# A change to a kernel

A Trainium2 kernel in raw Bass. Each change is traced through the code before it is run; then its result is given, and at the end why.

## The inputs

From the reference program:

~~~python
D_MODEL = 1024
BATCH = 1
SEQ = 128
DEPTH = 4
DEC_BATCH = 1
DEC_SEQ = 512
PAST_LEN = 128
GRID_W = 64
N_MIXERS = 3
N_HEADS = 16
N_KV_HEADS = 4
HEAD_DIM = D_MODEL // N_HEADS
Q_PER_KV = N_HEADS // N_KV_HEADS
QKV_DIM = (N_HEADS + 2 * N_KV_HEADS) * HEAD_DIM
WINDOW = 128
BLOCK = 128
ROPE_THETA = 10000.0
POOL_WINDOWS = (2, 4, 8, 16)
N_POOL_GROUPS = 4
POOL_GROUP_DIM = D_MODEL // N_POOL_GROUPS
N_FFT_GROUPS = 4
FFT_GROUP_DIM = D_MODEL // N_FFT_GROUPS
D_FF = ((8 * D_MODEL // 3 + 127) // 128) * 128
CONV_W = 3
EPS = 1e-6
NEG_INF = -1e30
N_ATTN_LAYERS = (DEPTH + 2) // 3
N_POOL_LAYERS = (DEPTH + 1) // 3
N_FFT_LAYERS = DEPTH // 3
kernel_name = 'hybrid_diffusion_prefix_trunk_step'
_drawn_inputs = setup_inputs
def setup_inputs(seed: int = 0) -> dict:
    key = jax.random.key(seed)
    ks = jax.random.split(key, 24)
    def nrm(k, shape, scale=1.0):
        return jax.random.normal(k, shape, jnp.float32) * scale
    cache_shape = (DEC_BATCH, N_ATTN_LAYERS, PAST_LEN, N_KV_HEADS, HEAD_DIM)
    return {
        'x_prompt': nrm(ks[0], (BATCH, SEQ, D_MODEL)),
        'x_sample': nrm(ks[1], (DEC_BATCH, DEC_SEQ, D_MODEL)),
        'cache_k': nrm(ks[2], cache_shape),
        'cache_v': nrm(ks[3], cache_shape),
        'c': nrm(ks[4], (DEC_BATCH, D_MODEL)),
        'c_ctx': nrm(ks[5], (D_MODEL,)),
        'norm_mix': 1.0 + nrm(ks[6], (DEPTH, D_MODEL), 0.1),
        'norm_ffn': 1.0 + nrm(ks[7], (DEPTH, D_MODEL), 0.1),
        'ada_w': nrm(ks[8], (DEPTH, D_MODEL, 6 * D_MODEL), 0.5 * D_MODEL ** -0.5),
        'ada_b': nrm(ks[9], (DEPTH, 6 * D_MODEL), 0.02),
        'attn_w_qkv': nrm(ks[10], (N_ATTN_LAYERS, D_MODEL, QKV_DIM), D_MODEL ** -0.5),
        'attn_q_norm': 1.0 + nrm(ks[11], (N_ATTN_LAYERS, HEAD_DIM), 0.1),
        'attn_k_norm': 1.0 + nrm(ks[12], (N_ATTN_LAYERS, HEAD_DIM), 0.1),
        'attn_sink': nrm(ks[13], (N_ATTN_LAYERS, N_HEADS)),
        'attn_w_o': nrm(ks[14], (N_ATTN_LAYERS, N_HEADS * HEAD_DIM, D_MODEL), (N_HEADS * HEAD_DIM) ** -0.5),
        'pool_w': nrm(ks[15], (N_POOL_LAYERS, N_POOL_GROUPS, POOL_GROUP_DIM, POOL_GROUP_DIM), POOL_GROUP_DIM ** -0.5),
        'pool_scale': 1.0 + nrm(ks[16], (N_POOL_LAYERS, D_MODEL), 0.1),
        'fnet_w': nrm(ks[17], (N_FFT_LAYERS, D_MODEL, D_MODEL), D_MODEL ** -0.5),
        'ffn_w_in': nrm(ks[18], (DEPTH, D_MODEL, 2 * D_FF), D_MODEL ** -0.5),
        'ffn_conv_w': nrm(ks[19], (DEPTH, CONV_W, 2 * D_FF), CONV_W ** -0.5),
        'ffn_conv_b': nrm(ks[20], (DEPTH, 2 * D_FF), 0.02),
        'ffn_w_out': nrm(ks[21], (DEPTH, D_FF, D_MODEL), D_FF ** -0.5),
    }
def setup_inputs(seed=0):
    import zlib
    import numpy as np
    out = dict(_drawn_inputs(seed))
    spreads = {}
    factors = {'cache_k': 3.174, 'attn_q_norm': 8.0, 'attn_sink': 8.0, 'ffn_conv_b': 5.079}
    for name, (base, spread) in spreads.items():
        noise = np.random.default_rng([zlib.crc32(name.encode()), seed]).standard_normal(out[name].shape)
        drawn = base * np.exp(spread * noise) if base else spread * noise
        out[name] = __import__('jax').numpy.asarray(drawn.astype(out[name].dtype))
    for name, factor in factors.items():
        out[name] = (out[name] * factor).astype(out[name].dtype)
    return out
~~~

## The kernel

This version passes the check below. Parts that the changes do not touch are left out, as marked.

~~~python
from contextlib import ExitStack
import numpy as np
import concourse.bass as bass
from concourse import mybir
F32 = mybir.dt.float32
F32R = mybir.dt.float32r
ALU = mybir.AluOpType
ACT = mybir.ActivationFunctionType
P = 128
D = 1024
KT = D // P
LAT, CTX = 512, 128
LAT0, CTX0 = 1, 514
NT = 644
NH = NT // 2
DEPTH = 4
KINDS = ("attn", "pool", "fnet", "attn")
HD = 64
NHEADS = 16
# ... lines 20 to 25 left out
EPS = 1e-6
# ... lines 27 to 29 left out
POOL_SPAN = [(max(P * b - REACH, 0), min(P * (b + 1) + REACH, LAT)) for b in range(LAT // P)]
POOL_AT = (0, P + REACH, P + REACH, 2 * P + 3 * REACH, 3 * P + 4 * REACH)
POOL_COLS = 4 * P + 4 * REACH
MIX_UNITS = {"attn": 20, "pool": 0, "fnet": 8}
FFN_UNITS = 2 * (2 * HALF + KT)
FIRST_CHUNKS = 2 * D // AW
COND_COLS = 62
ROW_COLS = 32
# ... lines 38 to 44 stand in the diff
        self.eng, self.sem, self.n, self.off = eng, sem, 0, 0
    def link(self, ins):
        self.n += 1
# ... lines 48 to 54 left out
def build(nc, t):
    with ExitStack() as ctx:
        def sb(name, shape, dt=F32, stack=None):
            return (stack or ctx).enter_context(nc.sbuf_tensor(name, shape, dt))
        def sem(name):
            return ctx.enter_context(nc.semaphore(name))
# ... lines 61 to 70 left out
        ada_bias = sb("ada_bias", [P, DEPTH, 48, 2])
        gains = sb("gains", [P, DEPTH, 2, KT, 2])
        gain_now = sb("gain_now", [P, KT, 2])
# ... lines 74 to 83 stand in the diff
        pick = sb("pick", [P, ROW_COLS])
# ... lines 85 to 90 stand in the diff
            sq = [sb(f"sq{s}", [P, NT], F32, a) for s in range(2)]
            sq_sum = sb("sq_sum", [P, NT], F32, a)
# ... lines 93 to 107 left out
        with ExitStack() as a:
            qkv = sb("qkv", [P, 12, NT], F32, a)
            v_tok = sb("v_tok", [P, 5, 256], F32, a)
            ck = sb("ck", [P, 2, P], F32, a)
            cv = sb("cv", [P, 256], F32, a)
            rope_cos = sb("rope_cos", [P, LAT], F32, a)
            rope_sin = sb("rope_sin", [P, LAT], F32, a)
            band = sb("band", [P, 512], F32, a)
            swapped = sb("swapped", [P, LAT], F32, a)
            prob = [sb(f"prob{s}", [P, 2, 516], F32, a) for s in range(2)]
# ... lines 118 to 139 left out
        ps = ctx.enter_context(nc.psum_tensor("ps", [P, 8, 512], F32))
        INV_LAT, INV_CTX = 4, 5
        SUMS = slice(256, 266)
        ADA_APART = ps[:, 6, 0:AW], ps[:, 7, 0:CT * ROW_COLS]
        ADA_SHARED = ps[:, 7, 0:AW], ps[:, 7, AW:AW + CT * ROW_COLS]
        Q0, K0, V0 = 4, 2, 0
        const_in = sem("const_in")
# ... lines 147 to 151 left out
        unit_done = sem("unit_done")
        taken = [sem(f"taken{s}") for s in range(2)]
        setup_done = sem("setup_done")
# ... lines 155 to 157 left out
        heads_summed = sem("heads_summed")
        inv_made = sem("inv_made")
# ... lines 160 to 165 stand in the diff
        conv_init = sem("conv_init")
        rms_made = sem("rms_made")
# ... lines 168 to 183 left out
        qk_ready = sem("qk_ready")
        v_turned = sem("v_turned")
        v_ready = sem("v_ready")
        s_done = sem("s_done")
# ... lines 188 to 194 stand in the diff
        o_done = sem("o_done")
        oh_made = sem("oh_made")
# ... lines 197 to 212 left out
        def wait_taken(eng, u):
            eng.wait_ge(taken[u % 2], u // 2 + 1)
        def sq_base(layer, second):
            return SQ0[layer] + (KT + (10 if KINDS[layer] == "attn" else 0) if second else 0)
# ... lines 217 to 223 stand in the diff
            return KINDS[layer] in ("pool", "fnet") and not second
        def halves(ap):
            return ap.rearrange("p (a b) -> p a b", a=2)
        def z_product(s):
            return ps[:].rearrange("p b n -> p (b n)")[:, (4 + 2 * s) * 512:(4 + 2 * s) * 512 + 5 * P]
        def product(s):
            return ps[:, 2 * s:2 * s + 2, 0:NH]
        units = []
        for layer, kind in enumerate(KINDS):
# ... lines 233 to 236 left out
            elif kind == "fnet":
# ... lines 238 to 241 left out
        assert len(units) == UNIT0[DEPTH]
        COND_CONSTS = ((cond_act, "cond"), (pick, "pick"))
        CONSTS = ((ada_bias, "ada_bias"), (gains, "gains"), (pool_scale, "pool_scale"),
                  (two_heads, "two_heads"), (ident, "ident"), (conv, "conv"),
# ... lines 246 to 252 stand in the diff
        BLOCKS = ((1, 2, 3), (0, 1, 2, 3), (0, 1, 2, 3), (0, 1, 3), (1,))
        WORK = [(nb, tile) for nb in range(5) for tile in range(KT)]
# ... lines 255 to 257 left out
        def out_bank(layer, w):
            return ps[:, 6 + (w % 2 if layer else 0), 0:P]
        block = ctx.enter_context(nc.Block())
        @block.sync
        def _(sp):
# ... lines 263 to 287 left out
            for dst, src in CONSTS:
                sp.dma_start(dst[:], t[src]).then_inc(const_in, 16)
# ... lines 290 to 295 left out
            for layer, kind in enumerate(KINDS):
                u0 = UNIT0[layer]
                if layer and kind != "pool":
                    load_units(u0, 2)
                    sp.wait_ge(unit_done, u0)
# ... lines 301 to 308 left out
                for n in range(MIX_UNITS[kind]):
# ... lines 310 to 313 left out
                    if kind == "attn" and n == 13:
                        sp.wait_ge(qk_ready, 10 * (a + 1))
                        sp.wait_ge(qkv_out, 12 * (a + 1))
                        sp.dma_start(t["new_k"][a], qkv[:, K0:K0 + 2, CTX0:CTX0 + CTX]).then_inc(out_sent, 16)
                        sp.dma_start(t["new_v"][a], qkv[:, V0:V0 + 2, CTX0:CTX0 + CTX]).then_inc(out_sent, 16)
# ... lines 319 to 324 left out
                for half in range(2):
# ... lines 326 to 348 left out
                    if half and layer + 1 < DEPTH and KINDS[layer + 1] == "pool":
                        sp.wait_ge(ada_mm, NCH * (layer + 2))
                        sp.dma_start(ada_w[0][:], t["w_pool"]).then_inc(w_pool_in, 16)
            for o in range(KT):
                wait_taken(sp, UNIT0[DEPTH] - KT + o)
                sp.dma_start(t["y"][:, o, :], x[:, o, :]).then_inc(out_sent, 16)
            sp.wait_ge(out_sent, 16 * (4 + KT))
        @block.gpsimd
# ... lines 357 to 362 stand in the diff
            for s in range(2):
                pool.memset(u_pad[s][:], 0.0).then_inc(setup_done, 1)
            pool.memset(rstd[:], 1.0).then_inc(setup_done, 1)
            for hx in (h_hi, h_lo):
                for a0, n in PADS:
                    pool.memset(hx[:, :, a0:a0 + n].bitcast(F32), 0.0).then_inc(setup_done, 1)
            for layer in range(DEPTH):
                for second in (False, True):
# ... lines 371 to 374 left out
                            pool.wait_ge(sq_added, (KT - 1) * m + kk - 1)
                        pool.tensor_tensor(sq_sum[:], sq_sum[:], sq[kk % 2][:], ALU.add).then_inc(sq_added, 1)
# ... lines 377 to 383 stand in the diff
                            end = KEYS[nb][1] if nb == 4 else 512
                            head = 8 * (tile // 4) + tile % 4
                            if w - w0 >= 3:
# ... lines 387 to 394 stand in the diff
                pe.wait_ge(lo_made, u + 1)
                if prior is None or not isinstance(prior, int) or prior > 0:
                    pe.wait_ge(taken[par], prior)
                for kk in range(k):
# ... lines 399 to 403 left out
                    for n, (w, b) in enumerate(((w_hi, b_hi), (w_hi, b_lo), (w_lo, b_hi))):
                        for hf in range(2):
                            mm = pe.matmul(ps[:, 2 * par + hf, 0:NH], w[par][:, kk, :],
                                           b[:, hf * NH:(hf + 1) * NH],
                                           start=(kk == 0 and n == 0), stop=(kk == k - 1 and n == 2))
                mm.then_inc(unit_done, 1)
# ... lines 410 to 413 left out
            def unit_pair(u, layer, second):
                def tile(s, kk):
                    if kk == 0:
                        pe.wait_ge(lo_made, u + s + 1)
                        if u:
                            wait_taken(pe, u - 2 + s)
                    pe.wait_ge(hl_made, low_base(layer, second) + kk + 1)
                    for n, (w, b) in enumerate(((w_hi, h_hi), (w_hi, h_lo), (w_lo, h_hi))):
                        for hf in range(2):
                            mm = pe.matmul(ps[:, 2 * s + hf, 0:NH], w[s][:, kk, :],
                                           b[:, kk, hf * NH:(hf + 1) * NH],
                                           start=(kk == 0 and n == 0), stop=(kk == KT - 1 and n == 2))
                    if kk == KT - 1:
                        mm.then_inc(unit_done, 1)
# ... lines 428 to 437 left out
            def block_sums(src, sel, cols):
                for tb in range(5):
                    at = TOKEN_BLOCKS[tb]
                    c0 = SUMS.start + 2 * tb
                    mm = pe.matmul(ps[:, INV_CTX, c0:c0 + cols], src[:, at:at + P], sel, start=True, stop=True)
                return mm
            def turn_back(r):
                pe.wait_ge(inv_made, r + 1)
                for tb in range(5):
                    out = ps[:, INV_LAT, tb * P:(tb + 1) * P] if tb < 4 else ps[:, INV_CTX, 0:P]
                    mm = pe.transpose(out, inv_wide[:, tb, :], ident[:])
                mm.then_inc(inv_turned, 1)
            def sum_squares(layer, second):
# ... lines 451 to 454 left out
                if second and KINDS[layer] == "attn":
                    pe.wait_ge(ol_made, 40 * (layer // 3 + 1))
                block_sums(sq_sum, ones[:], 1).then_inc(sum_done, 1)
            def sum_heads(layer, i):
                a = layer // 3
# ... lines 460 to 466 stand in the diff
            def chunk_turn(c):
                return c // 2 if c < 2 else c // 2 - (FIRST_CHUNKS - 2) // 2
            def ada_multiply(batch, b, par, turn, out=ADA_APART):
# ... lines 470 to 479 left out
                for r in range(2):
                    for j in range(4):
                        mm = pe.matmul(out[0][32 * j:32 * j + 32, :],
# ... lines 483 to 485 left out
                mm.then_inc(ada_mm, 1)
            def ada_turn(batch, out=ADA_APART):
                pe.wait_ge(ada_row, batch + 1)
                for n in range(CT):
                    mm = pe.matmul(out[1][:, n * ROW_COLS:(n + 1) * ROW_COLS], ada_rows[:, n * P:(n + 1) * P],
                                   pick[:], start=True, stop=True)
                mm.then_inc(ada_col, 1)
            pe.wait_ge(setup_done, N_SETUP)
# ... lines 494 to 498 left out
            pe.wait_ge(const_in, 16 * len(CONSTS))
            for layer, kind in enumerate(KINDS):
                u0 = UNIT0[layer]
# ... lines 502 to 504 left out
                if kind == "attn":
                    a = layer // 3
                    unit_pair(u0, layer, False)
# ... lines 508 to 526 stand in the diff
                    def scores(w):
                        nb, tile = WORK[w - w0]
# ... lines 529 to 534 stand in the diff
                            q = qkv[rows, Q0 + tile, TOKEN_BLOCKS[nb]:TOKEN_BLOCKS[nb] + P]
                            out = ps[:, 2 * (w % 2) + hd, :]
                            lo, hi = KEYS[nb]
                            first = TOKEN_BLOCKS[nb] + lo - P
                            mm = pe.matmul(out[:, lo:hi], q, qkv[rows, K0 + ga, first:first + hi - lo],
                                           start=True, stop=True)
                            if nb < 4:
                                mm = pe.matmul(out[:, 384:512], q, ck[rows, ga, :], start=True, stop=True)
                            mm.then_inc(s_done, 1)
                    def turn(w):
                        nb, _ = WORK[w - w0]
# ... lines 546 to 552 stand in the diff
                                mm = pe.transpose(ps[:, 4 + hd, b * P:(b + 1) * P],
                                                  prob[w % 3][:, hd, b * P:(b + 1) * P], ident[:])
                            mm.then_inc(t_done, 1)
                    def values(w):
                        nb, tile = WORK[w - w0]
                        ga = tile // 4
                        if w - w0 >= 2 or (w > w0 and layer == 0):
                            pe.wait_ge(ol_made, w - 1 if layer else w)
                        pe.wait_ge(pt_made, 2 * w + 2)
                        for b in BLOCKS[nb]:
                            for hd in range(2):
                                kv = slice(HD * (2 * ga + hd), HD * (2 * ga + hd + 1))
                                v = cv[:, kv] if b == 3 else v_tok[:, nb - 1 + b, kv]
                                mm = pe.matmul(out_bank(layer, w)[HD * hd:HD * hd + HD, :], v,
                                               probT[w % 2][hd][:, b * P:(b + 1) * P],
                                               start=(b == BLOCKS[nb][0]), stop=(b == BLOCKS[nb][-1]))
                        mm.then_inc(o_done, 1)
                    scores(w0)
# ... lines 571 to 576 stand in the diff
                            turn(w - 1)
                        c = chunk_of_work(layer, w)
# ... lines 579 to 583 left out
                    for n in range(12, 20):
                        unit(u0 + n, n % 2, KT, h_tiles, None, (u0 + n) // 2)
                elif kind == "pool":
                    def group_product(n):
# ... lines 588 to 593 left out
                        for tb in range(5):
                            at = TOKEN_BLOCKS[tb]
                            for kk in range(2):
                                mm = pe.matmul(ps[:, 4 + 2 * par + tb // 4, (tb % 4) * P:(tb % 4 + 1) * P],
                                               h_whole[:, 2 * g + kk, at:at + P], ada_w[0][:, n, kk * P:(kk + 1) * P],
                                               start=(kk == 0), stop=(kk == 1))
                        mm.then_inc(z_done, 1)
                    def pooling(n):
# ... lines 602 to 604 left out
                        if n < 2:
                            wait_taken(pe, u0 - 2 + n)
                        else:
                            pe.wait_ge(pool_taken, n - 1)
                        for tb in range(5):
                            t0, t1 = POOL_SPAN[tb] if tb < 4 else (0, CTX)
                            mm = pe.matmul(ps[:, 2 * par + tb // 4, t0:t1], z[par][:, tb * P:(tb + 1) * P],
                                           pool_tab[:, g, POOL_AT[tb]:POOL_AT[tb] + t1 - t0],
                                           start=(tb in (0, 4)), stop=(tb in (3, 4)), skip_group_check=True)
                        mm.then_inc(pool_done, 1)
# ... lines 615 to 619 left out
                else:
                    pe.wait_ge(tabl_made, 2)
                    for g in range(4):
                        for tb in range(5):
# ... lines 624 to 628 left out
                            elif g:
                                if tb == 0:
                                    pe.wait_ge(fth_made, 7 * (g - 1) + 5)
                                else:
                                    pe.wait_ge(ftl_made, 6 * (g - 1) + tb + 1)
# ... lines 634 to 639 left out
                            mm.then_inc(ft_mm, 1)
# ... lines 641 to 644 left out
                        for c in range(2):
# ... lines 646 to 661 left out
                            mm.then_inc(ft_mm, 1)
# ... lines 663 to 702 left out
        def _(act):
# ... lines 704 to 711 left out
            def square_free(layer, second, kk):
# ... lines 713 to 718 left out
                elif m:
                    act.wait_ge(sq_added, (KT - 1) * m)
                    if second and KINDS[layer] == "attn":
                        act.wait_ge(heads_summed, 10 * (layer // 3 + 1))
# ... lines 723 to 734 left out
            def root(i, done, used, scale, cols):
                act.wait_ge(done, used)
                if i:
                    act.wait_ge(inv_made, i)
# ... lines 739 to 744 stand in the diff
                for kk in tiles:
                    if kk == 0:
                        act.wait_ge(gain_made, m + 1)
                        act.activation(h_hi[:, :, SH0:NT], mods[layer % 2][:, shift:shift + KT, :], ACT.Copy)
                    for at, n, cnd in STREAMS:
                        op = act.activation(h_hi[:, kk, at:at + n], x[:, kk, at:at + n], ACT.Identity,
                                            scale=gain_now[:, kk, cnd:cnd + 1])
# ... lines 752 to 757 left out
            def shifted(layer, tiles):
                md = mods[layer % 2]
                for kk in tiles:
                    act.wait_ge(xn_made, KT * (layer - 1) + kk + 1)
                    for at, n, cnd in STREAMS:
                        dst = h_whole if KINDS[layer] == "pool" else h_hi
                        op = act.activation(dst[:, kk, at:at + n], xn[kk % 2][:, at:at + n], ACT.Identity,
                                            bias=md[:, kk, cnd:cnd + 1])
# ... lines 766 to 771 left out
            act.wait_ge(setup_done, N_SETUP)
# ... lines 773 to 777 left out
            act.wait_ge(const_in, 16 * len(CONSTS))
            for layer, kind in enumerate(KINDS):
                u0 = UNIT0[layer]
                norm(layer, False, 1 if layer and not explicit(layer, False) else 0)
                if kind == "attn":
# ... lines 783 to 790 stand in the diff
                            act.wait_ge(heads_summed, 10 * a + i - 1)
                        elif i >= 0 and layer:
                            act.wait_ge(sq_added, (KT - 1) * (2 * layer + 1))
                        for at, nn, cnd in JOINED:
                            src, bias = scaled[n % 2][:, at:at + nn], scaled[n % 2][:, SH0 + cnd:SH0 + cnd + 1]
                            if i >= 0:
                                op = act.activation(sq[i % 2][:, at:at + nn], src, ACT.Square, bias=bias)
                                if cnd:
# ... lines 799 to 808 stand in the diff
                        for hd in range(2):
# ... lines 810 to 816 stand in the diff
                        b0, b1 = BLOCKS[nb][0] * P, (BLOCKS[nb][-1] + 1) * P
                        if w - w0 >= 2:
                            act.wait_ge(o_done, w - 1)
                        for hd in range(2):
                            act.wait_ge(t_done, 2 * w + hd + 1)
                            act.activation(probT[w % 2][hd][:, b0:b1], ps[:, 4 + hd, b0:b1],
                                           ACT.Copy).then_inc(pt_made, 1)
                    def out_hi(w):
                        nb, tile = WORK[w - w0]
# ... lines 826 to 848 left out
                if kind == "fnet":
# ... lines 850 to 852 left out
                    for g in range(4):
                        for tb in range(5):
                            act.wait_ge(ft_mm, 7 * g + tb + 1)
# ... lines 856 to 864 left out
                if kind != "pool":
                    for n in range(KT):
                        if n == KT - 1:
                            act.wait_ge(unit_done, u0 + MIX_UNITS[kind])
# ... lines 869 to 927 left out
        def _(dve):
# ... lines 929 to 936 left out
            def ada_copy(batch, end, out=ADA_APART):
                dve.wait_ge(ada_mm, end)
# ... lines 939 to 948 left out
            def invert(r, cols):
                dve.wait_ge(rms_made, r + 1)
                if r:
                    dve.wait_ge(inv_turned, r)
                dve.reciprocal(inv_rms[:, :, 0:cols], rms[:, :, 0:cols]).then_inc(inv_small, 1)
                dve.wait_ge(inv_small, r + 1)
                dve.tensor_copy(inv_wide[:].rearrange("p b (c n) -> p b c n", c=cols),
                                inv_rms[:, :, 0:cols].unsqueeze(3).broadcast_to((P, 5, cols, P // cols))
                                ).then_inc(inv_made, 1)
            def gain(layer, second):
# ... lines 959 to 962 left out
                dve.scalar_tensor_tensor(gain_now[:], md[:, sc:sc + KT, :], 1.0,
                                         gains[:, layer, int(second), :, :], ALU.add, ALU.mult).then_inc(gain_made, 1)
# ... lines 965 to 981 left out
            def norm(layer, second, first=0):
# ... lines 983 to 993 left out
                dve.tensor_copy(rstd[:, CTX0:CTX0 + CTX], ps[:, INV_CTX, 0:CTX]).then_inc(rstd_made, 1)
# ... lines 995 to 1018 left out
            def rescale(u, par):
                dve.wait_ge(unit_done, u + 1)
                dve.tensor_tensor(halves(scaled[par][:]), product(par), halves(rstd[:]),
                                  ALU.mult).then_inc(taken[par], 1)
            def update(u, par, o, gate):
                dve.wait_ge(unit_done, u + 1)
                for at, n, bank, col, cnd in ((1, NH - 1, 0, 1, 0), (NH, LAT + 1 - NH, 1, 0, 0),
                                              (CTX0, CTX, 1, CTX0 - NH, 1)):
                    if isinstance(o, int):
                        xt, gt = x[:, o, at:at + n], gate[:, o, cnd:cnd + 1]
                    else:
                        xt = x[:, bass.ds(o, 1), at:at + n].rearrange("p a n -> p (a n)")
                        gt = gate[:, bass.ds(o, 1), cnd]
                    op = dve.scalar_tensor_tensor(xt, ps[:, 2 * par + bank, col:col + n], gt, xt,
                                                  ALU.mult, ALU.add)
# ... lines 1034 to 1040 stand in the diff
            ada_add(0, 0, 0, FIRST_CHUNKS)
            for layer, kind in enumerate(KINDS):
                u0 = UNIT0[layer]
# ... lines 1044 to 1057 left out
                if kind == "attn":
                    a = layer // 3
                    r0 = RMS0[layer] + 1
                    dve.wait_ge(stage_in, 16 * STAGE_IN[layer])
                    def rotate(i):
                        n = K0 + i
# ... lines 1064 to 1096 stand in the diff
                        ga, r = tile // 4, tile % 4
                        lo, hi = KEYS[nb]
                        hi = 512 if nb < 4 else hi
                        if w - w0 >= 3:
                            dve.wait_ge(t_done, 2 * (w - 2))
                        for hd in range(2):
                            dve.wait_ge(s_done, 2 * w + hd + 1)
                            st = stat[:, w % 2, hd, :]
                            own.link(dve.tensor_tensor_reduce(
                                out=prob[w % 3][:, hd, lo:hi], in0=ps[:, 2 * (w % 2) + hd, lo:hi],
# ... lines 1107 to 1113 stand in the diff
                        lo, hi = KEYS[nb]
                        hi = 512 if nb < 4 else hi
                        dve.wait_ge(exp_made, 2 * w + 2)
                        st = stat[:, w % 2, :, :]
                        own.link(dve.reciprocal(st[:, :, 5:6], st[:, :, 2:3]))
                        for hd in range(2):
                            dve.tensor_scalar(prob[w % 3][:, hd, lo:hi], prob[w % 3][:, hd, lo:hi],
                                              st[:, hd, 5:6], None, ALU.mult).then_inc(p_ready, 1)
                    def out_lo(w):
                        nb, tile = WORK[w - w0]
                        cols = slice(TOKEN_BLOCKS[nb], TOKEN_BLOCKS[nb] + P)
                        dve.wait_ge(oh_made, w + 1)
                        dve.tensor_tensor(h_lo[:, tile, cols], out_bank(layer, w),
                                          h_hi[:, tile, cols].bitcast(F32), ALU.subtract).then_inc(ol_made, 1)
# ... lines 1128 to 1133 stand in the diff
                            out_lo(w - 3)
                        if layer == 0 and w == 35:
# ... lines 1136 to 1147 left out
                else:
                    if kind == "fnet":
                        for g in range(4):
                            for tb in range(4):
                                dve.wait_ge(fth_made, 7 * g + tb + 1)
                                dve.tensor_tensor(ab_lo[:, tb, :], ps[:, 4 + tb % 4, :],
                                                  ab_hi[:, tb, :].bitcast(F32), ALU.subtract).then_inc(ftl_made, 1)
# ... lines 1155 to 1186 left out
                def up_step(u, par, v, pair, tile, k_next, batch=None):
# ... lines 1188 to 1194 left out
                    dve.scalar_tensor_tensor(conv_out[par][:], u_pad[par][:, 2:NT + 2], cw(2), conv_out[par][:],
                                             ALU.mult, ALU.add).then_inc(conv_done, 1)
                    if par == 1:
# ... lines 1198 to 1200 left out
                        dve.tensor_tensor(prod[:], gate_act[:], conv_out[1][:], ALU.mult).then_inc(prod_made, 1)
# ... lines 1202 to 1240 left out
def shape_constants():
# ... lines 1242 to 1254 left out
    for g, w in enumerate(WINDOWS):
        for n, blocks in ((LAT, (0, 1, 3)), (CTX, (4,))):
            src, dst = np.arange(n)[:, None], np.arange(n)[None]
            first, end = np.clip(dst - w // 2, 0, n), np.clip(dst + w - w // 2, 0, n)
# ... lines 1259 to 1282 left out
def lay_out(i):
    def token_columns(lat, ctx_rows):
        out = np.zeros((P, KT, NT), np.float32)
        for rows, at in ((lat, LAT0), (ctx_rows, CTX0)):
# ... lines 1287 to 1302 left out
    heads = [8 * (tl // 4) + 4 * hd + tl % 4 for tl in range(KT) for hd in range(2)]
    qcols = np.concatenate([np.arange(HD * h, HD * h + HD) for h in heads])
    cols = np.concatenate([np.arange(D + 256, D + 512), np.arange(D, D + 256), qcols])
    pairs = [n for j in range(FT) for n in (j, FT + j)]
# ... lines 1307 to 1313 stand in the diff
        "cond": cond,
        "ada_w": i["ada_w"].reshape(DEPTH, KT, P, NCH, AW).transpose(0, 3, 2, 1, 4).reshape(-1, P, KT * AW),
        "ada_bias": twice(column(i["ada_b"])),
        "gains": twice(np.stack([column(i["norm_mix"]), column(i["norm_ffn"])], 2)),
# ... lines 1318 to 1347 left out
~~~

## The check

Each version is built for the chip and then run in the instruction-level simulator with its race detector on. The run must end, and the outputs must be finite and agree with the reference within bounds. A version can fail by a data race, a semaphore race, a deadlock, NaN or inf, wrong values, a read of memory that it has not written, or a refusal by the build. The simulator fills memory that was never written with NaN and refuses most reads of bytes that still belong to an earlier tile.

## Change 1, to the kernel above

~~~diff
--- before.py
+++ after.py
@@ -38,7 +38,7 @@
 SH0 = NT - 2
 UNIT0 = [sum(MIX_UNITS[k] + FFN_UNITS for k in KINDS[:i]) for i in range(DEPTH + 1)]
 SQ0 = [sum(2 * KT + (10 if k == "attn" else 0) for k in KINDS[:i]) for i in range(DEPTH)]
-RMS0 = [sum(2 + (10 if k == "attn" else 0) for k in KINDS[:i]) for i in range(DEPTH)]
+RMS0 = [sum(2 + (2 if k == "attn" else 0) for k in KINDS[:i]) for i in range(DEPTH)]
 STREAMS = ((LAT0, LAT, 0), (CTX0, CTX, 1))
 class Chain:
     def __init__(self, eng, sem):
@@ -74,10 +74,9 @@
         pool_scale = sb("pool_scale", [P, KT, 2])
         pool_gate = sb("pool_gate", [P, KT, 2])
         conv = sb("conv", [P, DEPTH * 2 * FT, 4])
-        head_gain = sb("head_gain", [P, 2, 2])
+        head_gain = sb("head_gain", [P, 2, 3])
         sink = sb("sink", [P, 2, NHEADS])
         neg_sink = sb("neg_sink", [P, 2, NHEADS])
-        sink_col = sb("sink_col", [P, 2, NHEADS])
         ones = sb("ones", [P, 1])
         two_heads = sb("two_heads", [P, 2])
         ident = sb("ident", [P, P])
@@ -85,6 +84,10 @@
         eps = sb("eps", [P, 1])
         u_pad = [sb(f"u_pad{s}", [P, NT + 2]) for s in range(2)]
         rstd = sb("rstd", [P, NT])
+        q_rms = sb("q_rms", [P, KT, 5, 2])
+        q_scale = sb("q_scale", [P, KT, 5, 2])
+        neg_scale = sb("neg_scale", [P, KT, 5, 2])
+        eps_wide = sb("eps_wide", [P, 1])
         rms = sb("rms", [P, 5, 2])
         inv_rms = sb("inv_rms", [P, 5, 2])
         with ExitStack() as a:
@@ -160,6 +163,10 @@
         inv_small = sem("inv_small")
         inv_turned = sem("inv_turned")
         qk_normed = sem("qk_normed")
+        q_root = sem("q_root")
+        q_inv = sem("q_inv")
+        q_scaled = sem("q_scaled")
+        rope_made = sem("rope_made")
         gain_made = sem("gain_made")
         qkv_out = sem("qkv_out")
         u_padded = sem("u_padded")
@@ -188,7 +195,6 @@
         max_made = sem("max_made")
         exp_made = sem("exp_made")
         p_ready = sem("p_ready")
-        sink_scaled = sem("sink_scaled")
         sink_put = sem("sink_put")
         t_done = sem("t_done")
         pt_made = sem("pt_made")
@@ -217,7 +223,7 @@
         def low_base(layer, second):
             return KT * (2 * layer + second - (layer > 1 or (layer == 1 and second)))
         def rms_base(layer, second):
-            return RMS0[layer] + (1 + (10 if KINDS[layer] == "attn" else 0) if second else 0)
+            return RMS0[layer] + (1 + (2 if KINDS[layer] == "attn" else 0) if second else 0)
         def last_update(layer, second, kk):
             return UNIT0[layer] + (MIX_UNITS[KINDS[layer]] if second else 0) - KT + kk
         def explicit(layer, second):
@@ -246,7 +252,7 @@
                   (head_gain, "head_gain"), (sink, "sink"))
         JOINED = ((LAT0, CTX0 - LAT0, 0), (CTX0, CTX, 1))
         PADS = ((0, LAT0), (LAT0 + LAT, 1), (CTX0 + CTX, NT - CTX0 - CTX))
-        N_SETUP = 5 + 2 * len(PADS)
+        N_SETUP = 6 + 2 * len(PADS)
         STAGE_IN = (5, 5, 5, 10)
         TOKEN_BLOCKS = [LAT0 + P * n for n in range(LAT // P)] + [CTX0]
         KEYS = ((128, 384), (0, 384), (0, 384), (0, 256), (128, 256))
@@ -357,6 +363,7 @@
         def _(pool):
             pool.memset(ones[:], 1.0).then_inc(setup_done, 1)
             pool.memset(eps[:], EPS).then_inc(setup_done, 1)
+            pool.memset(eps_wide[:], EPS * HD).then_inc(setup_done, 1)
             pool.sem_inc(conv_done, 2)
             pool.sem_inc(prod_made, 1)
             pool.sem_inc(fl_made, 1)
@@ -377,7 +384,8 @@
                     if KINDS[layer] == "attn" and not second:
                         a = layer // 3
                         w0 = 40 * a
-                        pool.wait_ge(sink_scaled, 1)
+                        if layer == 0:
+                            pool.wait_ge(const_in, 16 * len(CONSTS))
                         pool.wait_ge(qkv_out, 12 * (a + 1))
                         for w in range(w0, w0 + 40):
                             nb, tile = WORK[w - w0]
@@ -387,8 +395,10 @@
                                 pool.wait_ge(exp_made, 2 * (w - 2))
                             if nb == 4:
                                 pool.wait_ge(t_done, 2 * (w - 2))
-                            pool.tensor_copy(prob[w % 3][:, :, end:end + 1].rearrange("p h c -> p (h c)"),
-                                             sink_col[:, a, head:head + 5:4]).then_inc(sink_put, 1)
+                            pool.wait_ge(q_root, KT * a + tile + 1)
+                            pool.tensor_tensor(prob[w % 3][:, :, end:end + 1].rearrange("p h c -> p (h c)"),
+                                               sink[:, a, head:head + 5:4], q_rms[:, tile, nb, :],
+                                               ALU.mult).then_inc(sink_put, 1)
         @block.tensor
         def _(pe):
             def unit(u, par, k, rhs, ready=None, prior=None, middle=None):
@@ -460,7 +470,9 @@
                 pe.wait_ge(sq_made, SQ0[layer] + KT + i + 1)
                 pe.wait_ge(rstd_made, 2 * layer + 1)
                 if i:
-                    pe.wait_ge(qk_normed, 10 * a + i)
+                    pe.wait_ge(qk_normed, 2 * a + min(i, 2))
+                if i >= 3:
+                    pe.wait_ge(q_root, KT * a + i - 2)
                 block_sums(sq[i % 2], two_heads[:], 2).then_inc(heads_summed, 1)
             def turn_heads(layer, i):
                 turn_back(RMS0[layer] + 1 + i)
@@ -508,19 +520,18 @@
                     for n in range(2, 12):
                         unit(u0 + n, n % 2, KT, h_tiles, None, (u0 + n) // 2,
                              (lambda: sum_heads(layer, n - 3)) if n >= 3 else None)
-                        if n >= 3:
+                        if n in (3, 4):
                             turn_heads(layer, n - 3)
-                    sum_heads(layer, 9)
-                    for v in range(2):
-                        if v or a:
-                            pe.wait_ge(v_ready, 2 * a + v)
-                        for tb in range(5):
-                            at = TOKEN_BLOCKS[tb]
-                            mm = pe.transpose(ps[:, 6 + tb // 4, (tb % 4) * P:(tb % 4 + 1) * P],
-                                              qkv[:, V0 + v, at:at + P], ident[:])
-                        mm.then_inc(v_turned, 1)
-                        if v == 0:
-                            turn_heads(layer, 9)
+                        if n in (5, 8):
+                            v = (n - 5) // 3
+                            pe.wait_ge(qkv_out, 12 * a + v + 1)
+                            if v or a:
+                                pe.wait_ge(v_ready, 2 * a + v)
+                            for tb in range(5):
+                                at = TOKEN_BLOCKS[tb]
+                                mm = pe.transpose(ps[:, 6 + tb // 4, (tb % 4) * P:(tb % 4 + 1) * P],
+                                                  qkv[:, V0 + v, at:at + P], ident[:])
+                            mm.then_inc(v_turned, 1)
                     pe.wait_ge(v_ready, 2 * (a + 1))
                     pe.wait_ge(stage_in, 16 * STAGE_IN[layer])
                     w0 = 40 * a
@@ -529,6 +540,8 @@
                         ga = tile // 4
                         if w - w0 >= 2:
                             pe.wait_ge(max_made, 2 * (w - 1))
+                        if w - w0 < 2:
+                            wait_taken(pe, u0 + 10 + w - w0)
                         pe.wait_ge(qk_ready, 10 * a + tile + 3)
                         for hd in range(2):
                             rows = slice(HD * hd, HD * hd + HD)
@@ -546,7 +559,7 @@
                         for hd in range(2):
                             pe.wait_ge(p_ready, 2 * w + hd + 1)
                             if w == w0:
-                                pe.wait_ge(qk_normed, 10 * (a + 1))
+                                pe.wait_ge(q_root, KT * (a + 1))
                             if w - w0 >= 1:
                                 pe.wait_ge(pt_made, 2 * (w - 1) + hd + 1)
                             for b in BLOCKS[nb]:
@@ -571,6 +584,8 @@
                     for w in range(w0, w0 + 42):
                         if w + 1 < w0 + 40:
                             scores(w + 1)
+                        if w == w0:
+                            sum_heads(layer, 9)
                         if w - w0 >= 2:
                             values(w - 2)
                         if 1 <= w - w0 <= 40:
@@ -739,6 +754,11 @@
                 act.activation(rms[:, :, 0:cols],
                                ps[:, INV_CTX, SUMS].rearrange("p (b c) -> p b c", c=2)[:, :, 0:cols], ACT.Sqrt,
                                bias=eps[:, 0:1], scale=scale).then_inc(rms_made, 1)
+            def query_root(a, tile):
+                act.wait_ge(heads_summed, 10 * a + tile + 3)
+                act.activation(q_rms[:, tile, :, :],
+                               ps[:, INV_CTX, SUMS].rearrange("p (b c) -> p b c", c=2), ACT.Sqrt,
+                               bias=eps_wide[:, 0:1], scale=1.0).then_inc(q_root, 1)
             def gained(layer, second, tiles):
                 m = 2 * layer + second
                 shift = 24 if second else 0
@@ -783,8 +803,10 @@
                     a = layer // 3
                     for n in range(12):
                         i = n - K0
-                        if i >= 1:
+                        if i in (1, 2):
                             root(RMS0[layer] + i, heads_summed, 10 * a + i, 1.0 / HD, 2)
+                        elif i > 2:
+                            query_root(a, i - 3)
                         split_next(u0 + n)
                         wait_taken(act, u0 + n)
                         if i >= 2:
@@ -799,10 +821,10 @@
                                     op.then_inc(sq_made, 1)
                             op = act.activation(qkv[:, n, at:at + nn], src, ACT.Identity, bias=bias)
                         op.then_inc(qkv_out, 1)
-                    root(RMS0[layer] + 10, heads_summed, 10 * (a + 1), 1.0 / HD, 2)
+                    query_root(a, KT - 1)
                     w0 = 40 * a
                     def exps(w):
-                        nb, _ = WORK[w - w0]
+                        nb, tile = WORK[w - w0]
                         lo, hi = KEYS[nb]
                         hi = 512 if nb < 4 else hi
                         act.wait_ge(sink_put, w + 1)
@@ -810,7 +832,7 @@
                             st = stat[:, w % 2, hd, :]
                             act.wait_ge(max_made, 2 * w + hd + 1)
                             act.activation(prob[w % 3][:, hd, lo:hi + 1], prob[w % 3][:, hd, lo:hi + 1], ACT.Exp,
-                                           bias=st[:, 1:2], scale=HD ** -0.5,
+                                           bias=st[:, 1:2], scale=q_scale[:, tile, nb, hd:hd + 1],
                                            accum_out=st[:, 2:3]).then_inc(exp_made, 1)
                     def turned(w):
                         nb, _ = WORK[w - w0]
@@ -1034,7 +1056,6 @@
                 op.then_inc(taken[par], 1)
             dve.wait_ge(const_in, 16 * len(CONSTS))
             own.link(dve.tensor_scalar(neg_sink[:], sink[:], -1.0, None, ALU.mult))
-            dve.tensor_scalar(sink_col[:], sink[:], HD ** 0.5, None, ALU.mult).then_inc(sink_scaled, 1)
             for u in range(2):
                 split_lo(u, u, units[u][0])
             ada_copy(0, FIRST_CHUNKS)
@@ -1064,33 +1085,54 @@
                         dve.wait_ge(inv_turned, r0 + i + 1)
                         dve.wait_ge(qkv_out, 12 * a + n + 1)
                         lat = qkv[:, n, LAT0:LAT0 + LAT]
-                        which = 0 if n >= Q0 else 1
                         for tokens, inv in ((lat, ps[:, INV_LAT, :]),
                                             (qkv[:, n, CTX0:CTX0 + CTX], ps[:, INV_CTX, 0:CTX])):
-                            op = dve.scalar_tensor_tensor(tokens, tokens, head_gain[:, a, which:which + 1], inv,
+                            op = dve.scalar_tensor_tensor(tokens, tokens, head_gain[:, a, 1:2], inv,
                                                           ALU.mult, ALU.mult)
                         op.then_inc(qk_normed, 1)
-                        dve.wait_ge(qk_normed, 10 * a + i + 1)
+                        dve.wait_ge(qk_normed, 2 * a + i + 1)
+                        turn_pairs(lat)
+                    def turn_pairs(lat):
                         own.link(dve.stream_shuffle(swapped[:], lat, [(p + 16) % 32 for p in range(32)]))
                         own.link(dve.tensor_tensor(swapped[:], swapped[:], rope_sin[:], ALU.mult))
                         own.link(dve.tensor_tensor(lat, lat, rope_cos[:], ALU.mult))
                         dve.tensor_tensor(lat, lat, swapped[:], ALU.add).then_inc(qk_ready, 1)
+                    def query_tables():
+                        dve.wait_ge(qk_ready, 10 * a + 2)
+                        dve.tensor_scalar(rope_cos[:], rope_cos[:], head_gain[:, a, 0:1], None, ALU.mult)
+                        dve.tensor_scalar(rope_sin[:], rope_sin[:], head_gain[:, a, 2:3], None,
+                                          ALU.mult).then_inc(rope_made, 1)
+                        dve.wait_ge(rope_made, a + 1)
+                    def query(tile):
+                        n = Q0 + tile
+                        dve.wait_ge(q_root, KT * a + tile + 1)
+                        dve.reciprocal(q_scale[:, tile, :, :], q_rms[:, tile, :, :]).then_inc(q_inv, 1)
+                        dve.wait_ge(qkv_out, 12 * a + n + 1)
+                        prompt = qkv[:, n, CTX0:CTX0 + CTX]
+                        dve.tensor_scalar(prompt, prompt, head_gain[:, a, 0:1], None, ALU.mult)
+                        dve.wait_ge(q_inv, KT * a + tile + 1)
+                        dve.tensor_scalar(neg_scale[:, tile, :, :], q_scale[:, tile, :, :], -1.0, None,
+                                          ALU.mult).then_inc(q_scaled, 1)
+                        turn_pairs(qkv[:, n, LAT0:LAT0 + LAT])
                     for n in range(12):
                         if n >= 2:
                             dve.wait_ge(qkv_out, 12 * a + n - 1)
-                        if n >= 3:
+                        if n in (3, 4):
                             invert(r0 + n - 3, 2)
+                        if n in (6, 9):
+                            v = (n - 6) // 3
+                            dve.wait_ge(v_turned, 2 * a + v + 1)
+                            dve.tensor_copy(v_tok[:, 0:4, v * P:(v + 1) * P],
+                                            ps[:, 6, :].rearrange("p (b c) -> p b c", b=4))
+                            dve.tensor_copy(v_tok[:, 4, v * P:(v + 1) * P], ps[:, 7, 0:P]).then_inc(v_ready, 1)
                         rescale(u0 + n, n % 2)
                         split_next(u0 + n)
-                        if n >= 3:
+                        if n in (3, 4):
                             rotate(n - 3)
-                    invert(r0 + 9, 2)
-                    for v in range(2):
-                        dve.wait_ge(v_turned, 2 * a + v + 1)
-                        dve.tensor_copy(v_tok[:, 0:4, v * P:(v + 1) * P],
-                                        ps[:, 6, :].rearrange("p (b c) -> p b c", b=4))
-                        dve.tensor_copy(v_tok[:, 4, v * P:(v + 1) * P], ps[:, 7, 0:P]).then_inc(v_ready, 1)
-                    rotate(9)
+                        if n == 4:
+                            query_tables()
+                        if n > 4:
+                            query(n - 5)
                     w0 = 40 * a
                     def masked(w):
                         nb, tile = WORK[w - w0]
@@ -1107,7 +1149,10 @@
                                 in1=band[:, lo:hi], scale=1.0, scalar=-3e38, op0=ALU.add, op1=ALU.max,
                                 accum_out=st[:, 0:1]))
                             head = 8 * ga + 4 * hd + r
-                            dve.tensor_scalar(st[:, 1:2], st[:, 0:1], -(HD ** -0.5), neg_sink[:, a, head:head + 1],
+                            if w - w0 < KT and hd == 0:
+                                dve.wait_ge(q_scaled, KT * a + tile + 1)
+                            dve.tensor_scalar(st[:, 1:2], st[:, 0:1], neg_scale[:, tile, nb, hd:hd + 1],
+                                              neg_sink[:, a, head:head + 1],
                                               ALU.mult, ALU.min).then_inc(max_made, 1)
                     def normed(w):
                         nb, _ = WORK[w - w0]
@@ -1128,6 +1173,8 @@
                     for w in range(w0, w0 + 43):
                         if w < w0 + 40:
                             masked(w)
+                        if w == w0:
+                            query(KT - 1)
                         if 1 <= w - w0 <= 40:
                             normed(w - 1)
                         if w - w0 >= 3:
@@ -1307,7 +1354,9 @@
     w_in = unit_rows(i["ffn_w_in"], KT).reshape(DEPTH, 2 * FT, P, KT * P)[:, pairs].reshape(-1, P, KT * P)
     conv = np.concatenate([i["ffn_conv_w"], i["ffn_conv_b"][:, None]], 1)
     conv = column(conv)[:, :, :, pairs].transpose(0, 1, 3, 2).reshape(P, DEPTH * 2 * FT, 4)
-    head_gain = np.stack([np.tile(i["attn_q_norm"], (1, 2)), np.tile(i["attn_k_norm"], (1, 2))], -1)
+    partner = np.arange(P) // 32 * 32 + (np.arange(P) + 16) % 32
+    q_gain = np.tile(i["attn_q_norm"], (1, 2))
+    head_gain = np.stack([q_gain, np.tile(i["attn_k_norm"], (1, 2)), q_gain[:, partner]], -1)
     ck = i["cache_k"][0].reshape(2, P, 2, P).transpose(0, 3, 2, 1)
     out = {
         "x": token_columns(i["x_sample"][0], i["x_prompt"][0]),
~~~

### Trace

1. The hunks, in order.
 - `RMS0` and `rms_base` count 2 head roots per attention layer instead of 10.
 - `head_gain` grows to `[P, 2, 3]` and `sink_col` goes. `q_rms`, `q_scale` and `neg_scale` (`[P, 8, 5, 2]`) and `eps_wide` arrive.
 - Semaphores `q_root`, `q_inv`, `q_scaled` and `rope_made` come and `sink_scaled` goes. `N_SETUP` becomes 6 plus pads.
 - Pool: a memset of `eps_wide`; the sink column becomes `sink * q_rms`.
 - PE: new waits in `sum_heads`; turns only for the two keys; v transposes (banks 6, 7) at n = 5 and 8; a `wait_taken` in `scores`; `sum_heads(layer, 9)` inside the attention loop.
 - ACT: `query_root`, and `q_scale` as the scale of Exp.
 - DVE: `turn_pairs`, `query_tables`, `query`, moved v copies, `neg_scale` in `masked`.
 - Host: a third gain column taken at `partner`.

2. Algebra. `query_root` gives sqrt(sum + 64·EPS), which is 8·rms, so `q_scale` is HD^-0.5 / rms. Scores come from unnormalised q, and Exp multiplies by `q_scale` per query. The sink entry is sink·q_rms, which after the scale is sink. The bias is min(−scale·max, −sink), and the scale is positive, so the maximum keeps its place. RoPE with gain needs cos·g[p]·q[p] + sin·g[partner]·q[partner]. The shuffle takes `(p + 16) % 32` inside each 32, and `partner` is that same map. Prompt columns get only `head_gain[:, a, 0:1]`, as without rope they should. The values agree.

3. Layout. `block_sums` uses `src[:, at:at + P]` as stationary, so its output partitions are the tokens of block tb and its two columns are the heads. `q_rms[:, tile, nb, :]` is thus per query token, matching score rows. `sink[:, a, head:head + 5:4]` gives two elements: for head 11 these are 11 and 15. All three Pool operands are `[P, 2]` in SBUF, so no PSUM is touched by Pool. The ACT output and input are both `[P, 5, 2]`. The two pointer scalars in `masked` are both F32, so they have the same dtype, as the Trainium skill requires for two scalars in one Vector instruction.

4. Does anything read tables already scaled for queries as key tables? `rotate(0)` and `rotate(1)` run at n = 3 and 4, and `query_tables` follows at n = 4 after `dve.wait_ge(qk_ready, 10 * a + 2)`. Layer 3 must start from clean tables: `STAGE_IN = (5, 5, 5, 10)` loads five more stage tensors for it, and five are needed (ck, cv, two rope tables, band). The loading lines are left out; the count matches a reload. `rope_made` reaches a+1 before any query reads. The two writes share one increment on the second; the Vector queue is strict FIFO and the second is held until the pipe empties, so the wait covers both.

5. Sum slot in bank 5. `sum_heads(i)` overwrites columns 256:266. For i = 1, 2 the wait is `qk_normed` 2a+1, 2a+2, after which `rotate` has read banks 4 and 5. For i = 3 it is `q_root` 8a+1: `query_root(a, 0)`, which reads sum 2. For i = 9 it is 8a+7, tile 6, which reads sum 8. Each previous reader is waited for. `sq[i % 2]` is rewritten by ACT only after `heads_summed` 10a+i−1, unchanged.

6. Counts in the n loop, a = 0. At n = 5, PE `sum_heads(2)` waits for sq_made of n = 2, 3, 4; ACT `query_root(0, 0)` waits `heads_summed` 3, which that supplies; DVE `query(0)` waits `q_root` 1 and `qkv_out` 5, which ACT gave at its n = 4. At n = 8, tile 3 waits `heads_summed` 6 (sum 5). At n = 11, `query(6)` waits `q_root` 7, from sum 8 inside unit 11. PE's units need only `taken` of two units before, so no ring forms.

7. The moved v transposes. PE at n = 5 waits `qkv_out` 12a+1, then fills banks 6 and 7. DVE at n = 6 waits `v_turned` 2a+1, copies, and posts `v_ready`. PE at n = 8 waits `v_ready` 2a+1, and DVE at n = 9 takes the second. Could an earlier ada read of bank 6 or 7 still be running? `qkv_out` 12a+1 follows `taken` of unit u0, which DVE posts after anything it did at the layer's start, so DVE reads are ordered. `values` and the attention ada work come after `pe.wait_ge(v_ready, 2 * (a + 1))`.

8. Score banks. Formerly `v_ready` implied that units 10 and 11 had been rescaled; now `v_ready` comes at n = 9. The change adds `wait_taken(pe, u0 + 10 + w - w0)` for w−w0 = 0, 1. Unit 10 has par 0 (banks 0, 1), the banks of w0; unit 11 has banks 2, 3, those of w0+1. `UNIT0` and w0 are even, so the parities agree.

9. Tile 7 in the attention loop: is there a cycle? PE issues scores(w0), scores(w0+1), then `sum_heads(9)`, which waits `q_root` 8a+7 only. ACT is held in `query_root(a, 7)` until `heads_summed` 10(a+1), then proceeds. DVE runs `masked(w0)`, then `query(7)`, which waits `q_root` 8a+8. `masked(w0)` needs only scores(w0) and `q_scaled` 8a+1. None of these waits on exps. `turn(w0)` waits `q_root` 8(a+1), so bank 5 is not overwritten while ACT reads the last sums. scores(w0+7) wants `qk_ready` 10a+10, given by `query(7)` at w0. SP's wait at n = 13 wants the same count; the weight load lines around it are left out, but nothing up to `query(7)` needs units past 13.

10. Same-engine hazards. `swapped` is read by the last add of tile t and rewritten by the shuffle of t+1; between them `dve.wait_ge(q_inv, KT * a + tile + 1)` waits on an instruction later than the add. `neg_scale` is awaited once per tile through `q_scaled` at w−w0 < 8; later blocks use the same tiles. `q_scale` for ACT is covered, since `max_made` follows `q_scaled`, which follows `q_inv`. Pool's `q_rms` read waits `q_root`. In layer 3 ACT rewrites `q_rms` after having waited `sink_put` for all of layer 0, and DVE rewrites `q_scale` after `exp_made`.

11. Setup and root chain. Six single memsets (ones, eps, eps_wide, two u_pad, rstd) match `6 + 2 * len(PADS)`. `root` for the second norm has index RMS0+3, and inversions per attention layer number four: norm, two keys, norm. `invert` and `turn_back` follow the same index. Growth is about 850 bytes per partition; the full sum cannot be formed, nor the semaphore total.

12. Forecast: no fault was met. The riskiest new accesses are the score matmuls over banks 0–3, closed by the added `wait_taken`, and the late `sum_heads(layer, 9)`, closed by `pe.wait_ge(q_root, KT * (a + 1))`. What remains is what left-out lines may hold (overlaid scratch, space, the host transpose of `head_gain`). The version is expected to pass.

Verdict before the run: it passes the check (chance of passing: 84 in 100).

### Result

The version passed the check. It also gave the right result on a Trainium2 chip.

## Why change 1 passed

A near version failed with a data race:

~~~text
PsumBankConflict: PSUM bank conflict (core 0): DVE READ(ps) and the earlier PE WRITE(ps) both use PSUM bank 2, partitions 0-31, and nothing orders them: the earlier instruction is PE instruction #723 and engine DVE is only synchronized with PE instructions through #717.
Prior Instruction I-2291 :  PE Matmult out=[dt.float32@ps_set+1408:[[4096, 128], [1, 128]]] in=[dt.float32@ck_set:[[256, 64], [1, 128]], dt.float32@qkv_set+3221:[[7728, 64], [1, 128]]] start_tensor_calc=True stop_tensor_calc=True tile_size=(64, 128) tile_position=(0, 0)  update:S[s_done]++1
[cut]
~~~

From that version to this one:

~~~diff
--- before.py
+++ after.py
@@ -541,4 +541,6 @@
                         if w - w0 >= 2:
                             pe.wait_ge(max_made, 2 * (w - 1))
+                        if w - w0 < 2:
+                            wait_taken(pe, u0 + 10 + w - w0)
                         pe.wait_ge(qk_ready, 10 * a + tile + 3)
                         for hd in range(2):
~~~

The tightest place is the reuse of banks 2 and 3. `unit(u0 + 11, 1, ...)` leaves its product there, DVE `rescale` reads it, and `scores(w0 + 1)` writes the same banks. In the kernel before the change, `sum_heads(layer, 9)` stood ahead of the scores. Its `sq_made` wait needs ACT's squares of n = 11, and so `taken` of unit u0 + 11. `v_ready` also came after all twelve rescales. The change moves both: `v_ready` is complete at n = 9 and `sum_heads(layer, 9)` follows `scores(w0 + 1)`, whose `qk_ready` wait of 10a + 4 is met by `query(1)`.

The near version lacks only `wait_taken(pe, u0 + 10 + w - w0)`. Its PE #723 writes from offset 1408, column 384 of bank 2, and reads `ck` and `qkv` tile 1: the second matmul of `scores(w0 + 1)`. With four matmuls in `scores(w0)`, #717 fits the last matmul of unit 11, so the DVE read is likely its `rescale`.

For w0 the wait is spare: `sum_heads(layer, 8)` inside unit 11 already needs `taken` of unit 10. The rule, from the message and the Trainium skill's PSUM page, is that two engines on one bank and quadrant must be ordered.

The trace in hindsight. The forecast was right. Step 8 decided it: it found that `v_ready` no longer covers units 10 and 11, and named the added wait that does. It missed that `sum_heads(layer, 8)` already covers unit 10, so only the wait for unit 11 carries weight.

Step 4 is false where it says "the second is held until the pipe empties". Both table multiplies start in quadrant 0, so by the Trainium skill's rule the second is not held; what remains is the engine's in-order queue.

Step 6 is false where it says that PE's units "need only `taken` of two units before": `unit` also waits with `pe.wait_ge(lo_made, u + 1)`, and the `sum_heads` passed into it has waits of its own. Step 9 is false where it says that `sum_heads(9)` waits for `q_root` "only": the same function also waits for `sq_made`, `rstd_made` and `qk_normed`. The run ended, so these waits close no ring either.

Step 4 on the reload of the tables, step 9 on weight loads, and step 11 on space and semaphores rested on left-out lines. The pass settles these doubts for the check.

To carry over. When a consumer's wait is moved earlier and a helper's call later, recheck which wait still proves that another engine has emptied the PSUM bank about to be rewritten. Do it for each parity separately, since here one bank pair stayed covered and the other did not.
